# A change to a kernel

A Trainium2 kernel in Tile. Each change is traced through the code before it is run; then its result is given, and at the end why.

## The inputs

From the reference program:

~~~python
D_MODEL = 1024
BATCH = 1
SEQ = 128
DEPTH = 2
DEC_BATCH = 1
DEC_SEQ = 1024
PAST_LEN = 128
GRID_W = 64
N_MIXERS = 2
N_A = (DEPTH + 1) // 2
N_B = DEPTH // 2
HG_HEADS = 8
HG_DK = D_MODEL // HG_HEADS
HG_DV = D_MODEL // HG_HEADS
SCAN_CHUNK = 64
MIX_CHUNK = 128
ROWS_PER_CHUNK = MIX_CHUNK // GRID_W
CM_GROUPS = 8
CM_GROUP_W = D_MODEL // CM_GROUPS
D_FF = 4 * D_MODEL
N_MOD = 6
EPS = 1e-6
kernel_name = "hybrid_hgrn2_chunkmlp_diffusion_step"
_first_inputs = setup_inputs
_narrow_inputs = setup_inputs
~~~

The reference program's inputs, by name, type and shape:

~~~text
x_prompt: float32 [1, 128, 1024]
x_sample: float32 [1, 1024, 1024]
state_hgrn: float32 [1, 1, 2, 8, 128, 128]
c: float32 [1, 1024]
c_ctx: float32 [1024]
ada_w: float32 [2, 1024, 6144]
ada_b: float32 [2, 6144]
norm_mix_g: float32 [2, 1024]
norm_mlp_g: float32 [2, 1024]
mlp_w1: float32 [2, 1024, 4096]
mlp_w2: float32 [2, 4096, 1024]
hgrn_w_in: float32 [1, 1024, 5120]
hgrn_lb_logits: float32 [2, 2, 1024]
hgrn_onorm_g: float32 [1, 8, 128]
hgrn_w_out: float32 [1, 1024, 1024]
cm_w_in: float32 [1, 1024, 2048]
cm_ln_g: float32 [1, 1024]
cm_ln_b: float32 [1, 1024]
cm_w_s: float32 [1, 8, 128, 128]
cm_b_s: float32 [1, 8, 128]
cm_w_out: float32 [1, 1024, 1024]
final_norm_g: float32 [1024]
~~~

## The kernel

This version passes the check below. Parts that the changes do not touch are left out, as marked.

~~~python
from contextlib import ExitStack
import concourse.bass as bass
import concourse.tile as tile
from concourse import mybir
from concourse._compat import with_exitstack
F32 = mybir.dt.float32
F32R = mybir.dt.float32r
U8 = mybir.dt.uint8
AF = mybir.ActivationFunctionType
ALU = mybir.AluOpType
PSUM = bass.MemoryType.PSUM
EPS = 1e-6
T = 1152
NC = 9
TB = 384
NTB = 3
KD = 8
V_NORM_MIX = 0
V_NORM_MLP = 16
V_FINAL = 32
V_LN_G = 40
V_LN_B = 48
V_ONORM = 56
V_LOGIT = 64
V_COND = 96
V_ADA_B = 112
V_COLS = 208
def cut(t, off, dims):
    a = t[:]
    return bass.AP(a.tensor, a.offset + off, [list(a.ap[0])] + [list(d) for d in dims])
# ... lines 31 to 55 left out
):
    nc = tc.nc
    const = ctx.enter_context(tc.tile_pool(name="const", bufs=1))
    big = ctx.enter_context(tc.tile_pool(name="big", bufs=1))
    wpool = ctx.enter_context(tc.tile_pool(name="wpool", bufs=2))
    scr = ctx.enter_context(tc.tile_pool(name="scr", bufs=4))
    psum = ctx.enter_context(tc.tile_pool(name="psum", bufs=4, space=PSUM))
    vec_sb = const.tile([128, V_COLS], F32, name="vec_sb")
    nc.sync.dma_start(out=vec_sb, in_=vecs)
    id_sb = const.tile([128, 128], F32, name="id_sb")
    sel_sb = const.tile([128, 6], F32, name="sel_sb")
    pick = const.tile([128, 4], F32R, name="pick")
    mask_sb = const.tile([128, 5, 32], U8, name="mask_sb")
    ones_d = const.tile([128, 128], F32, name="ones_d")
    ones_h = const.tile([128, 128], F32, name="ones_h")
    eps_sb = const.tile([128, 1], F32, name="eps_sb")
    sc32 = const.tile([128, KD, 32], F32, name="sc32")
    sgc = const.tile([128, KD, 2], F32, name="sgc")
    mod = const.tile([128, 2, 48, 2], F32, name="mod")
    amod = const.tile([128, 4, KD, 2], F32, name="amod")
    lb = const.tile([128, 16], F32, name="lb")
    oml = const.tile([128, 16], F32, name="oml")
    lbm = const.tile([128, 16], F32, name="lbm")
# ... lines 79 to 86 left out
    def alloc_x():
        for k in range(KD):
            t = big.tile([128, T], F32, tag="X", name=f"x{k}", bufs=KD)
            xtiles[k] = t
    def ptile(name):
        return big.tile([128, TB], F32R, tag="P", name=name, bufs=48)
    def stile(name, n=TB):
        return scr.tile([128, n], F32, tag="s", name=name)
    def zps(name):
        return psum.tile([128, TB], F32, tag="z", name=name)
    def gps(name):
        return psum.tile([128, TB], F32, tag="g", name=name, bufs=3)
    def ranges(j):
        return [(0, 128, 0), (128, TB, 1)] if j == 0 else [(0, TB, 1)]
    def tbs(j):
        return slice(j * TB, (j + 1) * TB)
    specs = []
# ... lines 104 to 106 left out
    for part in range(2):
        for p in range(4):
            specs.append((w_out[part, p], [2, 4, 128], nc.vector if part == 0 else nc.gpsimd))
    def mlp_specs(l):
        for b in range(8):
            for n in range(4):
                specs.append((w1[l, 4 * b + n], [KD, 128], nc.gpsimd if b == 0 else nc.vector))
            for p in range(4):
                specs.append((w2[l, b, p], [2, 4, 128], nc.gpsimd if b == 7 else nc.vector))
# ... lines 116 to 124 left out
    wextra = []
    wrot = [0]
    raws = {}
    whl = {}
    wstate = {"load": 0, "split": 0, "use": 0}
    def w_load():
        i = wstate["load"]
        if i >= len(specs):
            return
        src, shape, _ = specs[i]
        raw = wpool.tile([128] + shape, F32, tag="raw", name="wraw", bufs=2)
        nc.sync.dma_start(out=raw, in_=src)
        raws[i] = raw
        wstate["load"] += 1
    def w_split():
        i = wstate["split"]
        if i >= len(specs):
            return
        if wstate["load"] <= i:
            w_load()
        _, shape, eng = specs[i]
        if wextra:
            wrot[0] = (wrot[0] + 1) % 4
            pool, sfx = (wextra[0], "x") if wrot[0] < 2 else (wpool, "")
        else:
            pool, sfx = wpool, ""
        raw = raws.pop(i)
        hi = pool.tile([128] + shape, F32R, tag="wh" + sfx, name="whi")
        lo = pool.tile([128] + shape, F32R, tag="wl" + sfx, name="wlo")
        nc.scalar.activation(hi, raw, AF.Copy)
        eng.tensor_tensor(out=lo, in0=raw, in1=hi.bitcast(F32), op=ALU.subtract)
        whl[i] = (hi, lo)
        wstate["split"] += 1
        while wstate["load"] < min(len(specs), wstate["split"] + (2 if wextra else 1)):
            w_load()
    def w_next():
        i = wstate["use"]
        wstate["use"] += 1
        while wstate["split"] <= i:
            w_split()
        return whl.pop(i)
    def w_ahead(depth=None):
        d = depth if depth is not None else (3 if wextra else 1)
        n = 0
        while wstate["split"] < wstate["use"] + d and n < 2:
            w_split()
            n += 1
    def mm3(ps, wh, wl, act, n, k0=0, k1=None):
        for k in range(k0, n if k1 is None else k1):
            ah, al = act(k)
            nc.tensor.matmul(ps, wh(k), ah, start=(k == 0), stop=False)
            nc.tensor.matmul(ps, wh(k), al, start=False, stop=False)
            nc.tensor.matmul(ps, wl(k), ah, start=False, stop=(k == n - 1))
    def mm_k(ps, w, act):
        mm3(ps, lambda k: w[0][:, k, :], lambda k: w[1][:, k, :], act, KD)
    def mm_p(ps, w, n2, act):
        mm3(ps, lambda k: w[0][:, n2, k, :], lambda k: w[1][:, n2, k, :], act, 4)
    def split(dst_h, dst_l, src, eng):
        nc.scalar.activation(dst_h, src, AF.Copy)
        eng.tensor_tensor(out=dst_l, in0=src, in1=dst_h.bitcast(F32), op=ALU.subtract)
    ada_pool = [wpool, "raw", 2]
    def ada_load(l, s, k0, per):
        pool, tag, bufs = ada_pool
        raw = pool.tile([128, per, 512], F32, tag=tag, name="adar", bufs=bufs)
        kp, k2 = divmod(k0, 2)
        nc.sync.dma_start(out=raw, in_=ada_w[s, kp, :, k2:k2 + per, :])
        return raw
    def ada_gen(slabs, depth=1, tag="n", per=2):
        todo = [(l, s, k0) for l, s in slabs for k0 in range(0, KD, per)]
        bufs = 1 if tag == "n" else 3
        ahead = [ada_load(*t, per) for t in todo[:depth]]
        ps = None
        for i, (l, s, k0) in enumerate(todo):
            yield
            if k0 == 0:
                ps = psum.tile([128, 512], F32, tag=tag, name="adaps", bufs=bufs)
            raw = ahead.pop(0)
            for k2 in range(per):
                kk = k0 + k2
                g = kk % 4
                nc.tensor.matmul(ps[32 * g:32 * g + 32, :], sc32[:, kk, :], raw[:, k2, :],
                                 start=(kk < 4), stop=(kk >= 4))
            if i + depth < len(todo):
                ahead.append(ada_load(*todo[i + depth], per))
            if k0 + per == KD:
                sbs = []
                for hf in range(2):
                    sb = stile("adas", 256)
                    nc.scalar.activation(sb, ps[:, hf * 256:(hf + 1) * 256], AF.Copy)
                    sbs.append(sb)
                yield
                pt = psum.tile([128, 4, 2], F32, tag=tag, name="adapt", bufs=bufs)
                for q in range(4):
                    nc.tensor.matmul(pt[:, q, :], sbs[q // 2][:, (q % 2) * 128:(q % 2 + 1) * 128], sel_sb[:, 0:2],
                                     start=True, stop=True)
                c0 = V_ADA_B + 48 * l + 4 * s
                nc.vector.tensor_tensor(out=mod[:, l, 4 * s:4 * s + 4, :], in0=pt,
                                        in1=vec_sb[:, c0:c0 + 4].unsqueeze(2).to_broadcast([128, 4, 2]), op=ALU.add)
    def ada_vec(l, s0, per, load, bc_tile, part):
        n = 48 - s0
        todo = [(qt, g) for qt in range(4) for g in range(n // per)]
        ahead = [load(*t) for t in todo[:2 // per or 1]]
        bc = None
        for i, (qt, g) in enumerate(todo):
            if g == 0:
                bc = bc_tile()
                for hf in range(2):
                    row = stile("row", 256)
                    nc.sync.dma_start(out=row, in_=crow[qt, hf].to_broadcast([128, 256]))
                    b = bc[:, hf * 256:(hf + 1) * 256]
                    yield
                    nc.scalar.activation(b, row, AF.Sigmoid)
                    nc.vector.tensor_tensor(out=b, in0=b, in1=row, op=ALU.mult)
            raw = ahead.pop(0)
            for p in range(per):
                if p % 2 == 0:
                    yield
                s = s0 + per * g + p
                for c in range(2):
                    acc = mod[:, l, s, c:c + 1] if qt == 0 else part[:, s - s0, c:c + 1]
                    junk = psum.tile([128, 256], F32, tag="g", name="junk", bufs=3)
                    nc.vector.scalar_tensor_tensor(out=junk, in0=raw[:, p], scalar=1.0,
                                                   in1=bc[:, c * 256:(c + 1) * 256],
                                                   op0=ALU.mult, op1=ALU.mult, accum_out=acc)
            j = i + (2 // per or 1)
            if j < len(todo):
                ahead.append(load(*todo[j]))
            if g == n // per - 1:
                c0 = V_ADA_B + 48 * l + s0
                add = part if qt else vec_sb[:, c0:c0 + n].unsqueeze(2).to_broadcast([128, n, 2])
                nc.vector.tensor_tensor(out=mod[:, l, s0:], in0=mod[:, l, s0:], in1=add, op=ALU.add)
    def ada_vec0():
        def load(qt, g):
            raw = wpool.tile([128, 4, 256], F32, tag="raw", name="adav", bufs=2)
            nc.sync.dma_start(out=raw, in_=ada_w0[qt, g])
            return raw
        def bc_tile():
            return psum.tile([128, 512], F32, tag="n", name="bc", bufs=1)
        return ada_vec(0, 16, 4, load, bc_tile, mod[:, 1, 16:, :])
    def ada_vec1(pool):
        part = pool.tile([128, 48, 2], F32, name="part")
        def load(qt, s):
            raw = pool.tile([128, 1, 256], F32, tag="ada", name="adav", bufs=2)
            nc.sync.dma_start(out=raw, in_=ada_w1[qt, s])
            return raw
        def bc_tile():
            return pool.tile([128, 512], F32, tag="bc", name="bc", bufs=1)
        return ada_vec(1, 0, 1, load, bc_tile, part)
    def make_a(i, k0=0, k1=KD):
        l, sub = divmod(i, 2)
        sc = mod[:, l, 24 * sub + 8 + k0:24 * sub + 8 + k1, :]
        g0 = (V_NORM_MIX if sub == 0 else V_NORM_MLP) + 8 * l
        g = vec_sb[:, g0 + k0:g0 + k1].unsqueeze(2).to_broadcast([128, k1 - k0, 2])
        nc.vector.scalar_tensor_tensor(out=amod[:, i, k0:k1], in0=sc, scalar=1.0, in1=g, op0=ALU.add, op1=ALU.mult)
    accs = {}
    sq_pool = [scr, "s", 4]
    def sq_step(j, k, eng=None):
        xs = xtiles[k][:, tbs(j)]
        if j not in accs:
            acc = scr.tile([128, TB], F32, tag="acc", name="acc", bufs=1)
            nc.scalar.activation(acc, xs, AF.Square)
            accs[j] = acc
        else:
            p, tag, n = sq_pool
            sq = p.tile([128, TB], F32, tag=tag, name="sq", bufs=n)
            nc.scalar.activation(sq, xs, AF.Square)
            (eng or (nc.vector if k == 7 else nc.gpsimd)).tensor_tensor(out=accs[j], in0=accs[j], in1=sq, op=ALU.add)
    rstds = {}
    def rms_fin(j, pool=None):
        ss = psum.tile([128, TB], F32, tag="n", name="ss", bufs=1)
        nc.tensor.matmul(ss, ones_d, accs.pop(j), start=True, stop=True)
        r = (pool or scr).tile([128, TB], F32, tag="rstd", name="rstd", bufs=1)
        nc.scalar.activation(r, ss, AF.Sqrt, bias=eps_sb[:, 0:1])
        nc.vector.reciprocal(r, r)
        rstds[j] = r
    H = {}
    def norm_a(i, j, k):
# ... lines 302 to 305 left out
        t = stile("nt")
        hh = ptile("hh")
        for a, b, c in ranges(j):
            sl = slice(j * TB + a, j * TB + b)
            av = amod[:, i, k, c:c + 1]
            bv = mod[:, l, 24 * sub + k, c:c + 1]
            nc.vector.scalar_tensor_tensor(out=t[:, a:b], in0=xtiles[k][:, sl], scalar=av, in1=r[:, a:b],
                                           op0=ALU.mult, op1=ALU.mult)
            nc.scalar.activation(hh[:, a:b], t[:, a:b], AF.Identity, bias=bv)
        return t, hh
    def norm_b(i, j, k, t, hh):
        l, sub = divmod(i, 2)
        hl = ptile("hl")
        for a, b, c in ranges(j):
            bv = mod[:, l, 24 * sub + k, c:c + 1]
            nc.vector.scalar_tensor_tensor(out=hl[:, a:b], in0=t[:, a:b], scalar=bv,
                                           in1=hh[:, a:b].bitcast(F32), op0=ALU.add, op1=ALU.subtract)
        H[k, j] = (hh, hl)
    def norm_gen(i, j, fin=True, k0=0, k1=KD):
        if fin:
# ... lines 326 to 328 left out
        for k in range(k0, k1):
            cur = norm_a(i, j, k)
            if last:
                norm_b(i, j, k - 1, *last)
                yield
            last = cur
        norm_b(i, j, k1 - 1, *last)
        yield
    def drain(g):
        for _ in g:
            pass
    def step(g):
        next(g, None)
    def hact(j):
        return lambda k: H[k, j]
    def resid(l, m, n, j, ps):
        for a, b, c in ranges(j):
            xs = xtiles[n][:, j * TB + a:j * TB + b]
            g = mod[:, l, 8 * m + n, c:c + 1]
            nc.vector.scalar_tensor_tensor(out=xs, in0=ps[:, a:b], scalar=g, in1=xs, op0=ALU.mult, op1=ALU.add)
    def qstep(queue):
        while queue:
            try:
                next(queue[0])
                return True
            except StopIteration:
                queue.pop(0)
        return False
    def qdrain(queue):
        while qstep(queue):
            pass
    def idle():
        return iter(())
    def first_groups(body, pend):
        ws = [w_next()]
        for j in range(NTB):
            for i in range(3):
                if j == 0 and i > 0:
                    ws.append(w_next())
                if i == 0 and j < 2:
                    while len(pend) > 2 - j:
                        qstep(pend)
                body(i, ws[i], j)
                if j == 2 and i > 0:
                    w_split()
                for _ in range(3):
                    qstep(pend)
                if j == 1 and i == 2:
                    qdrain(pend)
    def tail_groups(bodies, make_norm, per_step, lag, per_w):
        queue = []
        for j in range(NTB):
            for n, body in enumerate(bodies):
                if j and n == lag:
                    queue.append(make_norm(j - 1))
                body(j)
                for _ in range(per_step):
                    qstep(queue)
                if j == 0 and n == 0:
                    w_ahead()
                if j == NTB - 1 and n >= per_w and n % per_w == 0:
                    w_split()
        queue.append(make_norm(NTB - 1))
        return queue
    with tc.manual_schedule():
        l0 = vec_sb[:, V_LOGIT:V_LOGIT + 16]
        l1 = vec_sb[:, V_LOGIT + 16:V_LOGIT + 32]
        nc.vector.tensor_tensor(out=lbm, in0=l0, in1=l1, op=ALU.max)
        nc.vector.tensor_tensor(out=lb, in0=l0, in1=lbm, op=ALU.subtract)
        nc.vector.tensor_tensor(out=oml, in0=l1, in1=lbm, op=ALU.subtract)
        nc.scalar.activation(lb, lb, AF.Exp)
        nc.scalar.activation(oml, oml, AF.Exp)
        nc.vector.tensor_tensor(out=oml, in0=oml, in1=lb, op=ALU.add)
        nc.vector.reciprocal(lbm, oml)
        nc.vector.tensor_tensor(out=lb, in0=lb, in1=lbm, op=ALU.mult)
        nc.vector.tensor_scalar(out=oml, in0=lb, scalar1=-1.0, scalar2=1.0, op0=ALU.mult, op1=ALU.add)
        alloc_x()
        nc.sync.dma_start(out=sel_sb, in_=sel)
        nc.vector.tensor_copy(pick, sel_sb[:, 2:6])
        for k in range(KD):
            nc.sync.dma_start(out=xtiles[k][:, tbs(0)], in_=xT[k, :, tbs(0)])
        zp0 = {}
        with tc.tile_pool(name="start", bufs=14, reuse_waits="tile") as sp:
            ada_pool[:] = [sp, "ada", 14]
            def steps(g, n):
                for _ in range(n):
                    step(g)
            def loads(j):
                for k in range(KD):
                    nc.sync.dma_start(out=xtiles[k][:, tbs(j)], in_=xT[k, :, tbs(j)])
            def squares(j, eng):
                for k in range(KD):
                    sq_step(j, k, eng)
            ada = ada_gen([(0, 2), (0, 0)], depth=8, tag="g")
            step(ada)
            w_load()
            loads(1)
            ada2 = ada_gen([(0, 3), (0, 1)], depth=8, tag="g")
            step(ada2)
            w_load()
            nc.sync.dma_start(out=id_sb, in_=ident)
            loads(2)
            squares(0, nc.vector)
            rms_fin(0, sp)
            steps(ada, 10)
            make_a(0, 0, 4)
            w_split()
            w0 = w_next()
            drain(norm_gen(0, 0, False, 0, 4))
            squares(1, nc.vector)
            def z0_half(j, k0, k1):
                if j not in zp0:
                    zp0[j] = zps("zps")
                mm3(zp0[j], lambda k: w0[0][:, k, :], lambda k: w0[1][:, k, :], hact(j), KD, k0, k1)
            z0_half(0, 0, 4)
            steps(ada2, 5)
# ... lines 445 to 449 left out
            drain(ada2)
            ada_pool[:] = [wpool, "raw", 2]
            drain(norm_gen(0, 0, False, 4, 8))
            z0_half(0, 4, 8)
        for k, _ in enumerate(norm_gen(0, 1, False, 4, 8)):
            sq_step(2, 2 * k, nc.gpsimd)
            sq_step(2, 2 * k + 1, nc.gpsimd)
        def start_norms():
            for _ in range(10):
                yield
            for _ in norm_gen(0, 2):
                yield
            mk = stile("mk", 160)
            nc.sync.dma_start(out=mk, in_=masks)
            nc.vector.tensor_copy(mask_sb.rearrange("p l t -> p (l t)"), mk)
            yield
        pend0 = start_norms()
        OG = {}
        ogt = {}
        with tc.tile_pool(name="gla", bufs=1, reuse_waits="tile") as gla:
            def z_groups(h):
                st = {}
                def silu(dst):
                    def f(j, ps):
                        s = stile("sig")
                        nc.scalar.activation(s, ps, AF.Sigmoid)
                        nc.vector.tensor_tensor(out=dst[:, tbs(j)], in0=ps, in1=s, op=ALU.mult)
                    return f
                def vtok(vt):
                    def f(j, ps):
                        s = stile("vT")
                        nc.scalar.activation(s, ps, AF.Copy)
                        return lambda: vtr(vt, j, s)
                    return f
                def vtr(vt, j, s):
                    tp = gps("vtp")
                    for c in range(3):
                        nc.tensor.transpose(tp[:, c * 128:(c + 1) * 128], s[:, c * 128:(c + 1) * 128], id_sb)
                    nc.scalar.activation(vt[:, 3 * j:3 * j + 3, :], tp.rearrange("p (c v) -> p c v", v=128), AF.Copy)
                def gate(F, d):
                    def f(j, ps):
                        Fs = F[:, d, tbs(j)]
                        nc.scalar.activation(Fs, ps, AF.Sigmoid)
                        nc.gpsimd.tensor_scalar(out=Fs, in0=Fs, scalar1=oml[:, 8 * d + h:8 * d + h + 1],
                                                scalar2=lb[:, 8 * d + h:8 * d + h + 1], op0=ALU.mult, op1=ALU.add)
                    return f
                evs = {}
                def begin(sect):
                    w = w_next()
                    if sect == 4:
                        og = big.tile([128, T], F32, tag="X", name=f"og{h}", bufs=KD)
                        ogt[h] = og
                        st["og"] = og
                        ev = silu(og)
                    elif sect == 3:
                        st["v"] = gla.tile([128, NC, 128], F32, tag="vtok", name="vtok", bufs=2)
                        ev = vtok(st["v"])
                    elif sect == 0:
                        st["q"] = gla.tile([128, T], F32, tag="q", name="q")
                        ev = silu(st["q"])
                    else:
                        if sect == 1:
                            st["F"] = gla.tile([128, 2, T], F32, tag="F", name="F")
                        ev = gate(st["F"], sect - 1)
                    evs[sect] = (w, ev)
                if h == 0:
                    st["v"] = gla.tile([128, NC, 128], F32, tag="vtok", name="vtok", bufs=2)
                    evs[3] = (w0, vtok(st["v"]))
                    seq = [(3, 0), (0, 0), (3, 1), (0, 1), (3, 2), (0, 2)]
                    seq += [(sect, j) for sect in (1, 2, 4) for j in range(NTB)]
                else:
                    seq = [(sect, j) for sect in (4, 3, 0, 1, 2) for j in range(NTB)]
                post = None
                for sect, j in seq:
                    if sect not in evs:
                        begin(sect)
                    w, ev = evs[sect]
                    if h == 0 and sect == 3 and j < 2:
                        ps = zp0[j]
                        if j == 1:
                            z0_half(1, 4, 8)
                    else:
                        ps = zps("zps")
                        mm_k(ps, w, hact(j))
                    if post:
                        post()
                    post = ev(j, ps)
                    if (j == 0 and h + j + (sect in (1, 2, 4)) > 0) or (h == 0 and sect == 3 and j == 2):
                        w_ahead()
                    yield st
                if post:
                    post()
            order = [(0, 0), (1, 2), (0, 1), (1, 1), (0, 2), (1, 0)]
            def gla_gen(h, st):
                q, F, vt, og = st["q"], st["F"], st["v"], st["og"]
                K = gla.tile([128, 2, T], F32, tag="K", name="K")
                Q = gla.tile([128, 2, T], F32, tag="Q", name="Q")
                A = gla.tile([128, NC, 128], F32, tag="A", name="A")
                A32 = gla.tile([128, NC, 32], F32, tag="A32", name="A32")
                TT = gla.tile([128, T + T // 2], F32, tag="TT", name="TT")
                for j in range(NTB):
                    nc.gpsimd.tensor_scalar(out=K[:, :, tbs(j)], in0=F[:, :, tbs(j)], scalar1=-1.0, scalar2=1.0,
                                            op0=ALU.mult, op1=ALU.add)
                ks = gla.tile([128, T], F32, tag="km", name="ks", bufs=2)
                nc.vector.tensor_tensor(out=ks, in0=K[:, 0, :], in1=K[:, 1, :], op=ALU.add)
                nc.vector.tensor_tensor(out=Q[:, 0, :], in0=q, in1=F[:, 1, :], op=ALU.mult)
                nc.vector.tensor_tensor(out=Q[:, 1, :], in0=q, in1=F[:, 0, :], op=ALU.mult)
                def kmix(hh):
                    return cut(K, 0, [[2 * hh, T // (2 * hh)], [T + hh, 2], [1, hh]])
                def kview(km, hh):
                    return km.rearrange("p (b two i) -> p b two i", two=2, i=hh)
                def blocks(name, lhs, cs, m, rhs):
                    ps = psum.tile([128, len(cs), m], F32, tag="g", name=name, bufs=3)
                    for i, c in enumerate(cs):
                        for b in range(128 // m):
                            t0 = c * 128 + m * b
                            nc.tensor.matmul(ps[m * b:m * b + m, i, :], lhs[:, t0:t0 + m], rhs(c, b),
                                             start=True, stop=True)
                    return ps
                def spread(ps, cs, m):
                    for b in range(128 // m):
                        nc.scalar.activation(A[m * b:m * b + m, cs, m * (b ^ 1):m * (b ^ 1) + m],
                                             ps[m * b:m * b + m], AF.Copy)
                km = gla.tile([128, T], F32, tag="km", name="km", bufs=2)
                nc.scalar.activation(kview(km, 1), kmix(1), AF.Copy)
                yield
                yield
                ps = blocks("aps", ks, range(NC), 32, lambda c, b: q[:, c * 128 + 32 * b:c * 128 + 32 * b + 32])
                nc.scalar.activation(A32, ps, AF.Copy)
                yield
                Tcur, t0c = F, 0
                hh = 1
                for lev in range(7):
                    nb = T // (2 * hh)
                    n = T // hh
                    Tn, t0n = TT, (0 if lev % 2 == 0 else T)
                    if lev < 5:
                        pss = [blocks("lps", km, range(NC), 32, lambda c, b: cut(
                            Q, c * 128 + 32 * b, [[2 * hh, 16 // hh], [T + hh, 2], [1, hh]]))]
                    else:
                        pss = [blocks("lps", km, cs, hh, lambda c, b: Q[:, 1 - b % 2, c * 128 + hh * (b ^ 1):
                                                                        c * 128 + hh * (b ^ 1) + hh])
                               for cs in ([range(NC)] if lev == 5 else [range(5), range(5, NC)])]
                    nc.gpsimd.tensor_tensor(out=cut(Tn, t0n, [[1, n]]), in0=cut(Tcur, t0c, [[2, n]]),
                                            in1=cut(Tcur, t0c + 1, [[2, n]]), op=ALU.mult)
                    nc.vector.tensor_tensor(out=kmix(hh), in0=kview(km, hh),
                                            in1=cut(Tcur, t0c + 1, [[2, nb], [n - 1, 2], [0, hh]]), op=ALU.mult)
                    if lev < 6:
                        km = gla.tile([128, T], F32, tag="km", name="km", bufs=2)
                        nc.scalar.activation(kview(km, 2 * hh), kmix(2 * hh), AF.Copy)
                    q0 = cut(Q, 0, [[2 * hh, nb], [1, hh]])
                    q1 = cut(Q, T + hh, [[2 * hh, nb], [1, hh]])
                    nc.vector.tensor_tensor(out=q0, in0=q0, in1=cut(Tcur, t0c + n + 1, [[2, nb], [0, hh]]), op=ALU.mult)
                    nc.vector.tensor_tensor(out=q1, in0=q1, in1=cut(Tcur, t0c, [[2, nb], [0, hh]]), op=ALU.mult)
                    if lev < 5:
                        nc.vector.copy_predicated(A32, mask_sb[:, lev:lev + 1, :].to_broadcast([128, NC, 32]), pss[0])
                    elif lev == 5:
                        spread(pss[0], slice(0, NC), 32)
                        for b in range(4):
                            nc.scalar.activation(A[32 * b:32 * b + 32, :, 32 * b:32 * b + 32],
                                                 A32[32 * b:32 * b + 32], AF.Copy)
                    else:
                        spread(pss[0], slice(0, 5), 64)
                        spread(pss[1], slice(5, NC), 64)
                    Tcur, t0c = Tn, t0n
                    hh *= 2
                    yield
                S = []
                for d in range(2):
                    Sd = gla.tile([128, 8, 128], F32, tag="km", name=f"S{d}", bufs=2)
                    S.append(Sd)
                    nc.sync.dma_start(out=Sd[:, 0 if d == 0 else 7, :], in_=state[d, h])
                for part in range(2):
                    for d, j in order[3 * part:3 * part + 3]:
                        tp = gps("ktp")
                        for c in range(3):
                            t0 = (3 * j + c) * 128
                            nc.tensor.transpose(tp[:, c * 128:(c + 1) * 128], K[:, d, t0:t0 + 128], id_sb)
                        nc.scalar.activation(K[:, d, tbs(j)], tp, AF.Copy)
                    yield
                for part in range(2):
                    for d, j in order[3 * part:3 * part + 3]:
                        ups = gps("ups")
                        cs = [3 * j + c for c in range(3)]
# ... lines 634 to 650 left out
                def o_part(j):
                    ops = gps("ops")
                    for c in range(3):
# ... lines 654 to 657 left out
                        if ci > 0:
                            nc.tensor.matmul(o, S[0][:, ci - 1, :], Q[:, 1, tk], start=False, stop=False)
                            nc.tensor.matmul(o, S[1][:, ci - 1, :], Q[:, 0, tk], start=False, stop=True)
                    ogs = og[:, tbs(j)]
                    nc.scalar.activation(cut(TT, j * TB, [[1, TB]]), ops, AF.Square)
                    nc.vector.scalar_tensor_tensor(out=ogs, in0=ops, scalar=vec_sb[:, V_ONORM + h:V_ONORM + h + 1],
                                                   in1=ogs, op0=ALU.mult, op1=ALU.mult)
# ... lines 665 to 670 left out
                ss = psum.tile([128, n4], F32, tag="g", name="oss", bufs=3)
                for b in range(4):
                    nc.tensor.matmul(ss[32 * b:32 * b + 32], ones_h[:, 0:32], cut(TT, b * n4, [[1, n4]]),
                                     start=True, stop=True)
                r = stile("orstd", n4)
                nc.scalar.activation(r, ss, AF.Sqrt, bias=eps_sb[:, 0:1])
                nc.vector.reciprocal(r, r)
                rh = scr.tile([128, n4], F32R, tag="s", name="rh")
                rl = scr.tile([128, n4], F32R, tag="s", name="rl")
                split(rh, rl, r, nc.vector)
                yield
                yield
                for b in range(4):
                    rp = psum.tile([128, n4], F32, tag="g", name="orp", bufs=3)
                    lhs = pick[:, b:b + 1].to_broadcast([128, 128])
                    nc.tensor.matmul(rp, lhs, rh, start=True, stop=False)
                    nc.tensor.matmul(rp, lhs, rl, start=False, stop=True)
                    ogs = og[:, b * n4:(b + 1) * n4]
                    nc.vector.tensor_tensor(out=ogs, in0=ogs, in1=rp, op=ALU.mult)
                    if b % 2:
                        yield
            def split_og(h, j):
                oh = ptile("oh")
                ol = ptile("ol")
                split(oh, ol, ogt[h][:, tbs(j)], nc.gpsimd)
                OG[h, j] = (oh, ol)
            def out_group(part, w, np_, n2, j):
                ps = zps("wops")
                mm_p(ps, w, n2, lambda k: OG[4 * part + k, j])
                resid(0, 2, 2 * np_ + n2, j, ps)
            ada = ada_vec0()
            cur = idle()
            prev = idle()
            slot = 0
            for h in range(8):
                for st in z_groups(h):
                    step(prev)
                    step(cur)
                    if h > 0 and slot % 4 != 3:
                        step(ada)
                    if h == 0:
                        for _ in range(5):
                            step(pend0)
                    slot += 1
                drain(prev)
                prev, cur = cur, gla_gen(h, st)
                step(cur)
            drain(ada)
            make_a(1)
            for j in range(NTB):
                for h in range(4):
                    split_og(h, j)
            alloc_x()
            for k in range(4):
                nc.sync.dma_start(out=xtiles[k], in_=xT[k])
            for np_ in range(3):
                w = w_next()
                for n2 in range(2):
                    for j in range(NTB):
                        out_group(0, w, np_, n2, j)
                        if j == 0 and n2 == 0:
                            w_ahead()
                        step(prev)
                        step(cur)
                        if np_ == 1 and n2 == 0:
                            for h in range(4, 7):
                                split_og(h, j)
                            if j == 2:
                                for k in range(4, 7):
                                    nc.sync.dma_start(out=xtiles[k], in_=xT[k])
            drain(prev)
            drain(cur)
            for j in range(NTB):
                split_og(7, j)
            nc.sync.dma_start(out=xtiles[7], in_=xT[7])
        rest = ctx.enter_context(tc.tile_pool(name="rest", bufs=2, reuse_waits="tile"))
        wextra.append(rest)
        sq_pool[:] = [rest, "sq", 3]
        w = w_next()
        for n2 in range(2):
            for j in range(NTB):
                out_group(0, w, 3, n2, j)
                w_ahead()
        ws = {}
        def wo_body(np_, n2):
            def f(j):
                if np_ not in ws:
                    ws[np_] = w_next()
                out_group(1, ws[np_], np_, n2, j)
                sq_step(j, 2 * np_ + n2)
            return f
        pend = tail_groups([wo_body(p, n2) for p in range(4) for n2 in range(2)], lambda j: norm_gen(1, j), 1, 3, 2)
        def mlp(l, pend, make_norm, yp, ada):
            hid = {}
            def a_body(n, w, j):
                ps = zps("aps1")
                mm_k(ps, w, hact(j))
                rl = stile("rl")
                nc.scalar.activation(rl, ps, AF.Relu)
                sq = stile("sqh")
                nc.scalar.activation(sq, rl, AF.Square)
                hh = yp.tile([128, TB], F32R, tag="Y", name="hidh")
                hl = yp.tile([128, TB], F32R, tag="Y", name="hidl")
                split(hh, hl, sq, nc.vector)
                hid[n % 4, j] = (hh, hl)
            def b_body(w, np_, n2, j):
                ps = zps("bps")
                mm_p(ps, w, n2, lambda k: hid[k, j])
                resid(l, 5, 2 * np_ + n2, j, ps)
            step(ada)
            for blk in range(8):
                if blk == 0:
# ... lines 783 to 786 left out
                for n in todo:
                    w = w_next()
                    for j in range(NTB):
                        a_body(n, w, j)
                        if j == 0:
                            w_ahead()
                        step(ada)
                if blk < 7:
                    for np_ in range(4):
                        w = w_next()
                        for n2 in range(2):
                            for j in range(NTB):
                                b_body(w, np_, n2, j)
                                if j == 0 and n2 == 0:
                                    w_ahead()
                                step(ada)
                else:
                    ws = {}
                    def t_body(np_, n2):
                        def f(j):
                            if np_ not in ws:
                                ws[np_] = w_next()
                            b_body(ws[np_], np_, n2, j)
                            sq_step(j, 2 * np_ + n2)
                        return f
                    drain(ada)
                    if l == 0:
                        make_a(2)
                        make_a(3)
                    return tail_groups([t_body(p, n2) for p in range(4) for n2 in range(2)], make_norm, 1, 3, 2)
        with tc.tile_pool(name="y0", bufs=24, reuse_waits="tile") as yp:
            with tc.tile_pool(name="adap", bufs=1, reuse_waits="tile") as ap:
                pend = mlp(0, pend, lambda j: norm_gen(2, j), yp, ada_vec1(ap))
        def gmlp(gm, pend):
            v = gm.tile([128, NC, 1024], F32, name="v")
# ... lines 822 to 824 left out
            for half in range(2):
                ws = [w_next()]
                for c in range(NC):
                    j, o = divmod(c, 3)
                    ps = psum.tile([128, 512], F32, tag="z", name="vps")
                    for k in range(KD):
                        if len(ws) <= k // 2:
                            ws.append(w_next())
                        wh, wl = ws[k // 2]
                        ah = H[k, j][0][:, o * 128:(o + 1) * 128]
# ... lines 835 to 837 left out
                        nc.tensor.matmul(ps, al, wh[:, k % 2, :], start=False, stop=(k == KD - 1))
                        if c == NC - 1 and k % 2 == 1 and k < KD - 1:
                            w_split()
                    nc.scalar.activation(v[:, c, half * 512:(half + 1) * 512], ps, AF.Gelu_apprx_tanh)
                    if half == 0 and c < 6:
                        for _ in range(4):
                            qstep(pend)
# ... lines 845 to 847 left out
                        if c == 5:
                            qdrain(pend)
                    if half == 1 and o == 2:
                        ln(gm, v, j)
            return v
        def ln(gm, v, j):
            mv = gm.tile([128, 3, 2], F32, tag="mv", name="mv", bufs=1)
            for i in range(3):
                bs = gm.tile([128, 2, 6], F32, tag="bs", name="bs", bufs=1)
# ... lines 857 to 859 left out
            rs = gm.tile([128, 3], F32, tag="lnr", name="lnr", bufs=1)
# ... lines 861 to 867 left out
        def s_load(gm, g):
            wsg = gm.tile([128, 128], F32, tag="wsg", name="wsg", bufs=2)
            nc.sync.dma_start(out=wsg, in_=w_s[g])
            bsg = gm.tile([128, 128], F32, tag="bsg", name="bsg", bufs=2)
            nc.sync.dma_start(out=bsg, in_=b_s[g:g + 1, :].to_broadcast([128, 128]))
            sw[g] = (wsg, bsg)
        def gmlp2(gm, v):
            US = {}
            c3 = "p (c t) -> p c t"
            def spatial(g, j, u, wsg, bias):
                sp = gps("sps")
                for c in range(3):
                    nc.tensor.matmul(sp[:, c * 128:(c + 1) * 128], v[:, 3 * j + c, g * 128:(g + 1) * 128], wsg,
                                     start=True, stop=True)
                s = stile("s")
                nc.vector.scalar_tensor_tensor(out=s.rearrange(c3, t=128), in0=sp.rearrange(c3, t=128),
                                               scalar=vec_sb[:, V_LN_G + g:V_LN_G + g + 1],
                                               in1=bias.unsqueeze(1).to_broadcast([128, 3, 128]),
                                               op0=ALU.mult, op1=ALU.add)
                us = v[:, 3 * j:3 * j + 3, g * 128:(g + 1) * 128]
                nc.vector.tensor_tensor(out=us, in0=s.rearrange(c3, t=128), in1=u.rearrange(c3, t=128), op=ALU.mult)
            def us_split(g, j):
                uh = ptile("uh")
                ul = ptile("ul")
                src = v[:, 3 * j:3 * j + 3, g * 128:(g + 1) * 128]
                nc.scalar.activation(uh.rearrange(c3, t=128), src, AF.Copy)
                eng = nc.gpsimd if g % 4 == 3 else nc.vector
                eng.tensor_tensor(out=ul.rearrange(c3, t=128), in0=src, in1=uh.bitcast(F32).rearrange(c3, t=128),
                                  op=ALU.subtract)
                US[g, j] = (uh, ul)
            for g in range(8):
# ... lines 899 to 903 left out
                for j in range(NTB):
# ... lines 905 to 908 left out
                    if j == 0:
                        w_ahead()
                        rps = psum.tile([128, 128], F32, tag="g", name="rowsum", bufs=3)
# ... lines 912 to 918 left out
            def o_body(n, w, j):
                ps = zps("cops")
                mm_k(ps, w, lambda k: US[k, j])
                resid(1, 2, n, j, ps)
# ... lines 923 to 931 left out
            def t_body(i):
                def f(j):
                    if i not in ws:
                        ws[i] = w_next()
                    o_body(4 + i, ws[i], j)
                    if j > 0:
                        sq_step(j, i)
                    sq_step(j, 4 + i)
                return f
            return tail_groups([t_body(i) for i in range(4)], lambda j: norm_gen(3, j), 2, 1, 1)
        lnb = const.tile([128, KD], F32, name="lnb")
        nc.vector.tensor_scalar(out=lnb, in0=vec_sb[:, V_LN_B:V_LN_B + 8], scalar1=128.0, scalar2=None, op0=ALU.mult)
        with tc.tile_pool(name="gm", bufs=1, reuse_waits="tile") as gm:
            v = gmlp(gm, pend)
            pend = gmlp2(gm, v)
        def final_gen(j):
            rms_fin(j)
            yield
            r = rstds.pop(j)
            for k in range(KD):
                y = stile("y")
                nc.vector.scalar_tensor_tensor(out=y, in0=xtiles[k][:, tbs(j)],
                                               scalar=vec_sb[:, V_FINAL + k:V_FINAL + k + 1], in1=r,
                                               op0=ALU.mult, op1=ALU.mult)
                nc.sync.dma_start(out=yT[k, :, tbs(j)], in_=y)
                yield
        with tc.tile_pool(name="y1", bufs=24, reuse_waits="tile") as yp:
# ... lines 959 to 961 left out
    def f(a):
        return np.ascontiguousarray(a)
    def cols(a):
        return a.reshape(-1, 128).T
# ... lines 966 to 999 left out
_OUTS = [("yT", (KD, 128, T)), ("new_state", (2, 8, 128, 128))]
def kernel(**inputs):
# ... lines 1002 to 1006 left out
    args = [nc.dram_tensor(n, a.shape, mybir.dt.from_np(a.dtype), kind="ExternalInput").ap() for n, a in arrays.items()]
    for n, shape in _OUTS:
        args.append(nc.dram_tensor(n, shape, F32, kind="ExternalOutput").ap())
# ... lines 1010 to 1015 left out
~~~

## The check

Each version is built for the chip and then run in the instruction-level simulator with its race detector on. The run must end, and the outputs must be finite and agree with the reference within bounds. A version can fail by a data race, a semaphore race, a deadlock, NaN or inf, wrong values, a read of memory that it has not written, or a refusal by the build. The simulator fills memory that was never written with NaN and refuses most reads of bytes that still belong to an earlier tile. Tile gives a tile its slot at its first write; tiles of one tag take their slots in the order in which the code first writes them, while other ready work may be reordered; a deadlock over slots is found when the kernel is built.

## Change 1, to the kernel above

~~~diff
--- before.py
+++ after.py
@@ -220,7 +220,7 @@
                 c0 = V_ADA_B + 48 * l + 4 * s
                 nc.vector.tensor_tensor(out=mod[:, l, 4 * s:4 * s + 4, :], in0=pt,
                                         in1=vec_sb[:, c0:c0 + 4].unsqueeze(2).to_broadcast([128, 4, 2]), op=ALU.add)
-    def ada_vec(l, s0, per, load, bc_tile, part):
+    def ada_vec(l, s0, per, load, bc_tile, part, junk_tile):
         n = 48 - s0
         todo = [(qt, g) for qt in range(4) for g in range(n // per)]
         ahead = [load(*t) for t in todo[:2 // per or 1]]
@@ -242,8 +242,7 @@
                 s = s0 + per * g + p
                 for c in range(2):
                     acc = mod[:, l, s, c:c + 1] if qt == 0 else part[:, s - s0, c:c + 1]
-                    junk = psum.tile([128, 256], F32, tag="g", name="junk", bufs=3)
-                    nc.vector.scalar_tensor_tensor(out=junk, in0=raw[:, p], scalar=1.0,
+                    nc.vector.scalar_tensor_tensor(out=junk_tile(), in0=raw[:, p], scalar=1.0,
                                                    in1=bc[:, c * 256:(c + 1) * 256],
                                                    op0=ALU.mult, op1=ALU.mult, accum_out=acc)
             j = i + (2 // per or 1)
@@ -253,14 +252,14 @@
                 c0 = V_ADA_B + 48 * l + s0
                 add = part if qt else vec_sb[:, c0:c0 + n].unsqueeze(2).to_broadcast([128, n, 2])
                 nc.vector.tensor_tensor(out=mod[:, l, s0:], in0=mod[:, l, s0:], in1=add, op=ALU.add)
-    def ada_vec0():
+    def ada_vec0(junk_tile):
         def load(qt, g):
             raw = wpool.tile([128, 4, 256], F32, tag="raw", name="adav", bufs=2)
             nc.sync.dma_start(out=raw, in_=ada_w0[qt, g])
             return raw
         def bc_tile():
             return psum.tile([128, 512], F32, tag="n", name="bc", bufs=1)
-        return ada_vec(0, 16, 4, load, bc_tile, mod[:, 1, 16:, :])
+        return ada_vec(0, 16, 4, load, bc_tile, mod[:, 1, 16:, :], junk_tile)
     def ada_vec1(pool):
         part = pool.tile([128, 48, 2], F32, name="part")
         def load(qt, s):
@@ -269,7 +268,9 @@
             return raw
         def bc_tile():
             return pool.tile([128, 512], F32, tag="bc", name="bc", bufs=1)
-        return ada_vec(1, 0, 1, load, bc_tile, part)
+        def junk_tile():
+            return psum.tile([128, 256], F32, tag="g", name="junk", bufs=3)
+        return ada_vec(1, 0, 1, load, bc_tile, part, junk_tile)
     def make_a(i, k0=0, k1=KD):
         l, sub = divmod(i, 2)
         sc = mod[:, l, 24 * sub + 8 + k0:24 * sub + 8 + k1, :]
@@ -384,7 +385,7 @@
                 body(j)
                 for _ in range(per_step):
                     qstep(queue)
-                if j == 0 and n == 0:
+                if j == 0 and n < 2:
                     w_ahead()
                 if j == NTB - 1 and n >= per_w and n % per_w == 0:
                     w_split()
@@ -546,6 +547,7 @@
                 Q = gla.tile([128, 2, T], F32, tag="Q", name="Q")
                 A = gla.tile([128, NC, 128], F32, tag="A", name="A")
                 A32 = gla.tile([128, NC, 32], F32, tag="A32", name="A32")
+                spare[:] = [cut(A, 0, [[1, 256]]), cut(A32, 0, [[1, 256]])]
                 TT = gla.tile([128, T + T // 2], F32, tag="TT", name="TT")
                 for j in range(NTB):
                     nc.gpsimd.tensor_scalar(out=K[:, :, tbs(j)], in0=F[:, :, tbs(j)], scalar1=-1.0, scalar2=1.0,
@@ -692,13 +694,14 @@
             def split_og(h, j):
                 oh = ptile("oh")
                 ol = ptile("ol")
-                split(oh, ol, ogt[h][:, tbs(j)], nc.gpsimd)
+                split(oh, ol, ogt[h][:, tbs(j)], nc.vector if h % 2 else nc.gpsimd)
                 OG[h, j] = (oh, ol)
             def out_group(part, w, np_, n2, j):
                 ps = zps("wops")
                 mm_p(ps, w, n2, lambda k: OG[4 * part + k, j])
                 resid(0, 2, 2 * np_ + n2, j, ps)
-            ada = ada_vec0()
+            spare = []
+            ada = ada_vec0(lambda: spare[0] if slot % 15 < 7 else spare[1])
             cur = idle()
             prev = idle()
             slot = 0
@@ -706,32 +709,35 @@
                 for st in z_groups(h):
                     step(prev)
                     step(cur)
-                    if h > 0 and slot % 4 != 3:
+                    if h > 0 and slot % 15 in (2, 3, 4, 5, 6, 9, 10, 11, 12, 13, 14):
                         step(ada)
                     if h == 0:
                         for _ in range(5):
                             step(pend0)
+                    if h == 7 and slot % 15 > 12:
+                        for hh in range(4):
+                            split_og(hh, slot % 15 - 13)
                     slot += 1
                 drain(prev)
                 prev, cur = cur, gla_gen(h, st)
                 step(cur)
             drain(ada)
             make_a(1)
-            for j in range(NTB):
-                for h in range(4):
-                    split_og(h, j)
+            for h in range(4):
+                split_og(h, 2)
             alloc_x()
             for k in range(4):
                 nc.sync.dma_start(out=xtiles[k], in_=xT[k])
-            for np_ in range(3):
+            for np_ in range(4):
                 w = w_next()
-                for n2 in range(2):
+                for n2 in range(2 if np_ < 3 else 1):
                     for j in range(NTB):
                         out_group(0, w, np_, n2, j)
                         if j == 0 and n2 == 0:
                             w_ahead()
                         step(prev)
-                        step(cur)
+                        if j < 2 or n2 == 0 or np_ == 2:
+                            step(cur)
                         if np_ == 1 and n2 == 0:
                             for h in range(4, 7):
                                 split_og(h, j)
@@ -746,11 +752,9 @@
         rest = ctx.enter_context(tc.tile_pool(name="rest", bufs=2, reuse_waits="tile"))
         wextra.append(rest)
         sq_pool[:] = [rest, "sq", 3]
-        w = w_next()
-        for n2 in range(2):
-            for j in range(NTB):
-                out_group(0, w, 3, n2, j)
-                w_ahead()
+        for j in range(NTB):
+            out_group(0, w, 3, 1, j)
+            w_ahead()
         ws = {}
         def wo_body(np_, n2):
             def f(j):
~~~

### Trace

**Step 1. The hunks.**
- `ada_vec` and `ada_vec0` take a `junk_tile` callback. `ada_vec1` keeps its PSUM tag "g" junk.
- `tail_groups`: `if j == 0 and n < 2` calls `w_ahead` one more time (tags "raw", "wh", "wl").
- `gla_gen` sets `spare` to 256-element views of `A` and `A32`.
- `split_og` uses VectorE for odd heads.
- `spare`, and a lambda that picks A for `slot % 15 < 7` and A32 otherwise.
- The `ada` steps move to slots 2–6 and 9–14. The splits of heads 0–3 for j = 0, 1 move into head 7, slots 13 and 14 (tag "P").
- The output loop runs `range(4)`, with np_ = 3 doing n2 = 0 only. Two `step(cur)` calls are skipped.
- After `rest` opens, only `out_group(0, w, 3, 1, j)` remains, and no `w_next` is called there.

**Step 2. Junk operands.** The output is now SBUF F32, in0 is `raw` in SBUF, and in1 is `bc` in PSUM tag "n". That is one PSUM input, which the Trainium skill's PSUM page allows VectorE. The op is legal.

**Step 3. Does junk overwrite live A or A32?** `gla_gen(h)` takes step 1 at the end of head h. In head h+1, slot 0 is the empty second step, slot 1 writes A32, and slots 2–8 run lev 0–6. A is first written with real data at lev 5, slot 7. Junk goes to A in slots 2–6, before that, and the spreads plus the diagonal copies of lev 5 and lev 6 then cover every 32x32 block of A. A32 is last read at lev 5, and junk uses it from slot 9. The next A32 is first written in slot 1 of the following head, and `spare` is renewed before that. No live value is lost.

**Step 4. Is the old A free when junk first writes the new one in slot 2?** The reads in `o_part` are partly left out. The printed part reads Q, a tag with one slot, and the next Q is written in the next generator's step 1. So the passing order already places those reads before that step, which precedes slot 2. Nothing printed contradicts this.

**Step 5. Ada count.** There are 32 items with two yields each plus 8 for `bc`, so 72 yields and 73 steps. Seven heads offer 77. The generator finishes inside the loop.

**Step 6. Do the early `split_og` calls find P slots?** All 48 are held by H. At slot 13 the yielded group is (2, 1), so the last reads of `H[k, 0]` were issued at slot 12, and the eight oldest P tiles are `H[0..3, 0]`. At slot 14 every H read has been issued. `ogt[0..3]` were completed when gla(0..3) were drained, gla(3) at the end of head 5. The P order (heads 0–3 for j = 0, then 1, then 2) equals the old one. This one holds.

**Step 7. Weights in the output loop.** Let u be the spec index of `w_out[1, 0]`, so np_ = 3 of part 0 is u-1. At np_ = 2, `w_ahead` (depth 1) splits u-1, giving split = u. At np_ = 3, `w_next` returns u-1 and sets use = u; then `if j == 0 and n2 == 0: w_ahead()` finds u < u+1 and splits u. `wextra` is still empty, so `pool, sfx = wpool, ""`: u lands in wpool tag "wh", in the slot that np_ = 2 left. `wrot` stays 0.

**Step 8. After `rest` opens.** The first `w_ahead` has depth 3, use = u, split = u+1:
- u+1: wrot = 1, below 2, so it goes to `rest` tag "whx".
- u+2: wrot = 2, so it goes to wpool. That needs the slot of u-1, whose readers for j = 1, 2 come later in the code.

Does u+2 already jam? ScalarE waits for matmuls of the next two groups. Those need u-1, OG and "z" tiles, and "z" tiles are freed by VectorE's `resid`. The `lo` of part 1 runs on `nc.gpsimd`, so VectorE is not held. PE proceeds and ScalarE is released. Split is now u+3 and the other two calls do nothing.

**Step 9. First trip of `tail_groups`.** With j = 0, n = 0, `wo_body` calls `w_next` and gets u, so use = u+1. `w_ahead` finds u+3 < u+4 and splits u+3 with wrot = 3. The test `wrot[0] < 2` is false, so it goes to wpool again. Without this call, the first `w_next` for u+3 would make the same choice.

wpool has bufs=2 for "wh". Its live tiles are u and u+2, so u+3 is a third. Placement is wpool, rest, wpool, wpool for u to u+3. Before the change, u was split after `rest` was appended: wrot 1, 2, 3, 0 gave rest, wpool, wpool, rest, two and two.

**Step 10. Can u or u+2 be released first?** `wo_body` keeps `ws[np_]` for all three j. u is read at n = 0, 1 and u+2 at n = 4, 5, each for j = 0, 1, 2. u+3 is read at j = 0, n = 6. So the `hi` of u+3 waits for the matmuls of u at j = 2 (or u+2 at j = 2), while PE at j = 0, n = 6 waits for that `hi`.

**Step 11. Could PE take the j = 1 and j = 2 groups of u first?** Each group starts with `zps("wops")`, tag "z", and tiles of one tag are first written in code order. The "z" tile of j = 0, n = 6 precedes that of j = 1, n = 0. PE cannot pass it. The cycle closes: `hi`(u+3) → release of u → PE at j = 2 → "z" tile of j = 0, n = 6 → `hi`(u+3). "wl" has the same shape.

**Step 12. Remaining places.** Skipping two `step(cur)` calls only delays gla(7), and `drain(cur)` follows. The `n < 2` call at n = 1 finds split = u+4 and does nothing here. The other users of `tail_groups` come after the jam.

**Step 13. Weighing.** Junk in A and A32, the early splits and the raw loads hold. Four weight tiles that must live together now draw three slots from a two-slot tag, on every schedule. The forecast is a deadlock over the slots of "wh" (and "wl"), found at build.

Verdict before the run: it deadlocks (chance of passing: 4 in 100).

### Result

The version deadlocked.

~~~text
DeadlockException: Deadlock detected!
Tile whi_8986 (needed by I-8988, InstActivation from kernel.py::154) is waiting for a slot of tag 'wh' of pool 'wpool' (bufs=2); all of that tag's slots are held by whi_8845, whi_8935.
Tile wraw_8990 (needed by I-8991, InstDMACopy from kernel.py::136) is waiting for a slot of tag 'raw' of pool 'wpool' (bufs=2); all of that tag's slots are held by wraw_8933, wraw_8939.
If the tiles on a line above must be live at the same time, raise bufs= for their tag or give some of them another tag.
  line 1014, in kernel: with tile.TileContext(nc) as tc:
~~~

## Trying a fix

Steps 9 to 11 found it: whi_8845 and whi_8935 hold wpool's two "wh" slots as whi_8986 asks for a third; wraw_8990 waits behind it. The rotation must resume at 3. Step 12 missed a slip: with per_w = 1, `n < 2` splits a fifth weight too early.

~~~diff
--- before.py
+++ after.py
@@ -124,5 +124,5 @@
     mlp_specs(1)
     wextra = []
-    wrot = [0]
+    wrot = [3]
     raws = {}
     whl = {}
@@ -386,5 +386,5 @@
                 for _ in range(per_step):
                     qstep(queue)
-                if j == 0 and n < 2:
+                if j == 0 and n < per_w:
                     w_ahead()
                 if j == NTB - 1 and n >= per_w and n % per_w == 0:
~~~

Placement for u to u+4 becomes wpool, rest, rest, wpool, wpool: four consecutive weights always sit two and two, and u+3 takes the slot of u-1, already read. `n < per_w` keeps the extra call for both per_w = 2 tails and stops gmlp2 from blocking ScalarE on a weight read at j = 2. Slot counts and space stay equal. The risk left is the unproved junk and early-split part, which the build had hidden. Chance of passing: 85 in 100.

The patched version passed the check.

The run confirms that the two edits together let the version build and pass; it was not run on a chip. `wrot = [3]` cures the fault and keeps the early split of u. The value 3 is one choice, not a must: starting at 2 would place u to u+3 in wpool, wpool, rest, rest, also two and two, though no run tested it. `n < per_w` gives up the added call in the tail of `gmlp2`. No run tested that edit alone, and its reasoning rests on left-out lines, where `ws` is likely emptied. So the second slip stays reasoned, not proven.

## Why change 1 failed

The rule is the code's `bufs=2` for the weight tags, joined with Tile's first-write order: any four weights that a tail keeps live together must draw two slots from each pool. Before the change this held because u was split after `rest` opened, which gave rest, wpool, wpool, rest. In the tail of `gmlp2`, `if j == 0 and n == 0` split no weight beyond the four in use.

On a chip. The build stops while the instructions are being ordered, so no program exists and nothing reaches a chip.

The trace in hindsight. The forecast was right. Step 9 decided it, with the placement wpool, rest, wpool, wpool and its contrast with the earlier rest, wpool, wpool, rest; steps 10 and 11 closed the cycle. The recounts hold: 72 yields against 77 calls, split at u+3 before the first tail trip, and a third "wh" tile at n = 0.

The result fits step 8: the second holder is likely u+2, which did get its slot, so the jam comes one tile later. Step 12 sets the later users of `tail_groups` aside as coming after the jam. For this verdict that is enough, but a repair also has to count the tail of `gmlp2`.

Step 4 rests on partly left-out `o_part`, and step 6 on partly left-out `norm_gen`. The build stopped first, so the first result does not test them in the simulator, nor the junk writes into A and A32; the patched version keeps all of these and passes the check.

To carry over. When a loop trip that loads weights ahead moves across the point where a second pool joins an alternating rotation, recount which pool each tile draws, and compare the tiles that must live together with each tag's `bufs`. When a shared helper gains a call, make that count for each of its callers.
